# A change to a kernel

A Trainium2 kernel in Tile for eight cores. Each change is traced through the code before it is run; then its result is given, and at the end why.

## The inputs

From the reference program:

~~~python
D_MODEL = 1024
BATCH = 1
SEQ = 512
DEPTH = 2
GRID_W = 64
CTX_LEN = 256
Q_BLOCK = 128
ROPE_THETA = 10000.0
EPS = 1e-6
N_MOD = 6
N_BRANCH = 3
CONV_DIM = 512
CONV_WIDTH = 31
MLA_HEADS = 8
MLA_Q_RANK = 384
MLA_KV_RANK = 256
MLA_NOPE = 64
MLA_ROPE = 32
MLA_V = 64
MLA_QK = MLA_NOPE + MLA_ROPE
GQA_HEADS = 8
GQA_KV_HEADS = 2
GQA_HEAD_DIM = 64
GQA_GROUP = GQA_HEADS // GQA_KV_HEADS
D_FF = 2816
FFN_CONV_WIDTH = 3
MLA_SCALE = MLA_QK ** -0.5
GQA_SCALE = GQA_HEAD_DIM ** -0.5
SECTION_WIDTHS = (2 * CONV_DIM, MLA_Q_RANK, MLA_KV_RANK, MLA_ROPE,
                  GQA_HEADS * GQA_HEAD_DIM, GQA_KV_HEADS * GQA_HEAD_DIM, GQA_KV_HEADS * GQA_HEAD_DIM,
                  N_BRANCH * D_MODEL)
IN_COLS = 2 * CONV_DIM + MLA_Q_RANK + MLA_KV_RANK + MLA_ROPE + (GQA_HEADS + 2 * GQA_KV_HEADS) * GQA_HEAD_DIM + N_BRANCH * D_MODEL
kernel_name = 'hybrid_conv_mla_gqa_dit_trunk'
~~~

The reference program's inputs, by name, type and shape, before any split over the cores:

~~~text
x: bfloat16 [1, 512, 1024]
c: bfloat16 [1, 1024]
ctx: bfloat16 [1, 256, 1024]
c_ctx: bfloat16 [1024]
w_mod: bfloat16 [2, 1024, 6144]
b_mod: bfloat16 [2, 6144]
g_norm1: bfloat16 [2, 1024]
g_norm2: bfloat16 [2, 1024]
w_in: bfloat16 [2, 1024, 5536]
b_gate: bfloat16 [2, 3072]
conv_dw_w: bfloat16 [2, 31, 512]
conv_dw_b: bfloat16 [2, 512]
conv_ln_g: bfloat16 [2, 512]
conv_ln_b: bfloat16 [2, 512]
w_conv_out: bfloat16 [2, 512, 1024]
g_q_a: bfloat16 [2, 384]
w_q_b: bfloat16 [2, 384, 768]
g_kv_a: bfloat16 [2, 256]
w_kv_b: bfloat16 [2, 256, 1024]
g_mla_q: bfloat16 [2, 96]
g_mla_k: bfloat16 [2, 96]
w_mla_o: bfloat16 [2, 512, 1024]
g_gqa_q: bfloat16 [2, 64]
g_gqa_k: bfloat16 [2, 64]
w_gqa_o: bfloat16 [2, 512, 1024]
w_out: bfloat16 [2, 1024, 1024]
w_up: bfloat16 [2, 1024, 5632]
ffn_dw_w: bfloat16 [2, 3, 5632]
ffn_dw_b: bfloat16 [2, 5632]
w_down: bfloat16 [2, 2816, 1024]
~~~

## The kernel

This version passes the check below.

~~~python
import ml_dtypes
import numpy as np
import concourse.bass as bass
from concourse import mybir
AF = mybir.ActivationFunctionType
ALU = mybir.AluOpType
AX = mybir.AxisListType
BF = mybir.dt.bfloat16
F32 = mybir.dt.float32
F16 = mybir.dt.float16
FR = mybir.dt.float32r
EIGHT = ("core_a", "core_b", "hbm")
EPS = 1e-6
FB = (128, 128, 96)
def input_shard_spec():
    last3 = (None, None, EIGHT)
    last2 = (None, EIGHT)
    return {
        "x": last3, "ctx": last3, "w_mod": last3, "b_mod": last2,
        "g_norm1": last2, "g_norm2": last2,
        "conv_dw_w": last3, "conv_dw_b": last2, "conv_ln_g": last2, "conv_ln_b": last2,
        "w_conv_out": last3,
        "w_mla_o": last3, "w_gqa_o": last3, "w_out": last3,
        "w_down": (None, EIGHT, None),
    }
def rope_tables(rot, rows, cols):
    nf = rot // 4
    inv = 1.0 / (10000.0 ** (np.arange(nf, dtype=np.float32) / nf))
    ar, ac = rows[:, None] * inv, cols[:, None] * inv
    ang = np.concatenate([ar, ar, ac, ac], axis=-1)
    return np.cos(ang).T, np.sin(ang).T
def build_consts():
    eye = np.eye(128, dtype=np.float32)
    sel = np.zeros((128, 2), np.float32)
    sel[0:64, 0] = 1.0
    sel[64:128, 1] = 1.0
    rows = np.repeat(np.arange(8), 64).astype(np.float32)
    cols = np.tile(np.arange(64), 8).astype(np.float32)
    own = np.zeros((8, 96, 192), np.float32)
    own[:, :32, 0:32] = 1.0
    own[:, :32, 64:128] = 1.0
    for rot, c0 in ((32, 0), (64, 64)):
        c, s = (a.T for a in rope_tables(rot, rows, cols))
        s = s.reshape(512, 2, 2, rot // 4) * np.array([-1.0, 1.0], np.float32)[None, None, :, None]
        own[:, 32:, c0:c0 + rot] = c.reshape(8, 64, rot)
        own[:, 32:, c0 + rot:c0 + 2 * rot] = s.reshape(8, 64, rot)
    return (np.concatenate([eye, sel], 1).astype(ml_dtypes.bfloat16), eye, own)
class Stream:
    def __init__(self, name, n, nt, cond):
        self.name, self.n, self.nt, self.cond = name, n, nt, cond
        self.nb = n // 128
        self.nh = n // 2
def kernel(tc, ins, outs):
    from contextlib import ExitStack
    with ExitStack() as es:
        K(tc, ins, outs, es).run()
class K:
    def __init__(self, tc, ins, outs, es):
        self.tc, self.nc, self.ins, self.outs = tc, tc.nc, ins, outs
        self.const = es.enter_context(tc.sbuf_pool(name="const", bufs=1))
        self.wp = es.enter_context(tc.sbuf_pool(name="wts", bufs=1))
        self.ex = es.enter_context(tc.sbuf_pool(name="exch", bufs=1))
        self.wk = es.enter_context(tc.sbuf_pool(name="work", bufs=1))
        self.wk2 = es.enter_context(tc.sbuf_pool(name="work2", bufs=2))
        self.wkb = es.enter_context(tc.sbuf_pool(name="workb", bufs=14))
        self.wkf = es.enter_context(tc.sbuf_pool(name="workf", bufs=8))
        self.pb = es.enter_context(tc.psum_pool(name="pbig", bufs=6))
        self.psm = es.enter_context(tc.psum_pool(name="psml", bufs=2))
        self.C = Stream("c", 256, 32, 1)
        self.X = Stream("x", 512, 64, 0)
        self.es = es
        self.nsem = 0
        self.dsts = {}
        self.view = {}
    def big(self, dtype=F32):
        return self.pb.tile([128, 512], F32, name="big")
    def small(self, dtype=F32, cols=512):
        return self.psm.tile([128, cols], dtype, name="sml")
    def dst(self, name, shape, dtype=F16):
        if name not in self.dsts:
            self.dsts[name] = self.ex.tile(shape, dtype, name=name)
        return self.dsts[name]
    def gather(self, out, in_, pat, rearr=False, sizes=None):
        cc = self.cc
        sem = cc.sems[self.nsem]
        self.nsem += 1
        kw = {"rearrange": pat, "sizes": sizes} if rearr else {"repeat": pat}
        inc = cc.remote_dma_broadcast_einops(out, in_, remote_sem=sem, **kw)
        cc.wait_inc(sem, inc, acquire=[out])
    def rsq(self, out, ssq, scale, n, P=128):
        nc = self.nc
        v = self.wk2.tile([128, 32], F32, name="rsqv")
        nc.vector.tensor_scalar(v[0:P, 0:n], ssq, scale, EPS, ALU.mult, ALU.add)
        nc.gpsimd.tensor_tensor(out, v[0:P, 0:n], self.nhalf[0:P, 0:n], ALU.pow)
    def setup(self):
        nc, ins, const = self.nc, self.ins, self.const
        self.pid = nc.sync.partition_id()
        c1n, eyen, ownn = build_consts()
        d1, de, self.do = (nc.inline_tensor(a, name=n) for a, n in ((c1n, "kc1"), (eyen, "kce"), (ownn, "kco")))
        self.c1 = const.tile([128, 130], BF, name="c1")
        nc.sync.dma_start(out=self.c1[:], in_=d1[:, :])
        self.ident = self.c1[:, 0:128]
        self.sel = const.tile([128, 2], F16, name="sel")
        nc.vector.tensor_copy(self.sel[:], self.c1[:, 128:130])
        self.selb = self.c1[:, 128:130]
        self.identh = const.tile([128, 128], F16, name="identh")
        nc.vector.tensor_copy(self.identh[:], self.ident)
        self.identf = const.tile([128, 128], F32, name="identf")
        nc.vector.tensor_copy(self.identf[:], self.ident)
        self.identr = const.tile([128, 128], FR, name="identr")
        nc.vector.tensor_copy(self.identr[:], self.ident)
        self.nhalf = const.tile([128, 32], F32, name="nhalf")
        nc.vector.memset(self.nhalf[:], -0.5)
        self.ones32 = const.tile([128, 1], F32, name="ones32")
        nc.vector.memset(self.ones32[:], 1.0)
        self.ones = const.tile([128, 1], BF, name="ones")
        nc.vector.memset(self.ones[:], 1.0)
        s1 = const.tile([32, 128], BF, name="s1")
        nc.sync.dma_start(out=s1[0:8, :], in_=ins["c"][0, :].rearrange("(k p) -> k p", p=128))
        nc.scalar.dma_start(out=s1[8:16, :], in_=ins["c_ctx"][:].rearrange("(k p) -> k p", p=128))
        nc.scalar.dma_start(out=s1[16:28, :], in_=ins["b_mod"][:, :].rearrange("l (k p) -> (l k) p", p=128))
        nc.scalar.dma_start(out=s1[28:30, :], in_=ins["g_norm1"][:, :])
        nc.scalar.dma_start(out=s1[30:32, :], in_=ins["g_norm2"][:, :])
        xin = self.wk.tile([128, 6, 128], BF, name="xin")
        nc.scalar.dma_start(out=xin[:, 0:2, :], in_=ins["ctx"][0].rearrange("(b p) c -> p b c", p=128))
        nc.scalar.dma_start(out=xin[:, 2:6, :], in_=ins["x"][0].rearrange("(b p) c -> p b c", p=128))
        self.wmod = {}
        self.plg = self.param_loads()
        next(self.plg)
        self.load_wmod(0, lambda: self.some_params(3))
        pt = self.small(BF, 1024)
        nc.tensor.transpose(pt[:, 0:32], s1[:, :], self.ident[0:32, 0:32])
        self.p1 = const.tile([128, 32], F32, name="p1")
        nc.vector.tensor_copy(self.p1[:], pt[:, 0:32])
        th = const.tile([128, 16], F32, name="thc")
        nc.scalar.activation(th[:], self.p1[:, 0:16], AF.Tanh, scale=0.5)
        sc = const.tile([128, 16], F32, name="scf")
        nc.vector.scalar_tensor_tensor(sc[:], th[:], 1.0, self.p1[:, 0:16], ALU.add, ALU.mult)
        self.sc = const.tile([128, 8, 2, 2], BF, name="sc")
        scv = sc[:].rearrange("p (s k) -> p k s", s=2)
        nc.vector.tensor_scalar(scv, scv, 0.5, None, ALU.mult)
        nc.vector.tensor_copy(self.sc[:, :, 0, :], scv)
        nc.vector.tensor_tensor(self.sc[:, :, 1, :], scv, self.sc[:, :, 0, :], ALU.subtract)
        self.xT = {}
        for S, b0 in ((self.C, 0), (self.X, 2)):
            px = self.small(BF, 1024)
            for b in range(S.nb):
                nc.tensor.transpose(px[:, b * 128:b * 128 + 128], xin[:, b0 + b, :], self.ident)
            xt = const.tile([128, S.n], F32, name="xT" + S.name)
            nc.vector.tensor_copy(xt[:], px[:, 0:S.n])
            self.xT[S.name] = xt
    def some_params(self, k):
        for _ in range(k):
            next(self.plg, None)
    def load_wmod(self, l, between=lambda: None):
        nc, ins = self.nc, self.ins
        w = self.wp.tile([128, 8, 768], BF, name="w_mod", tag="modup")
        if l:
            self.hold(w)
        src = ins["w_mod"][l].rearrange("(k p) c -> p k c", p=128)
        for k in range(0, 8, 2):
            nc.sync.dma_start(out=w[:, k:k + 2, :], in_=src[:, k:k + 2, :])
            between()
        self.wmod[l] = w
    def hold(self, tile):
        ap = tile[:]
        while len(ap.shape) > 2:
            ap = ap[:, 0]
        self.nc.gpsimd.memset(ap[0:1, 0:1], 0.0)
    def param_loads(self):
        nc, ins, const, pid = self.nc, self.ins, self.const, self.pid
        ld = nc.sync.dma_start
        self.s2 = s2 = const.tile([80, 128], BF, name="s2")
        nc.gpsimd.memset(s2[:], 0.0)
        self.s3 = s3 = const.tile([32, 128], BF, name="s3")
        nc.gpsimd.memset(s3[:], 0.0)
        self.gr = gr = const.tile([1, 2, 320], BF, name="grow")
        self.own = const.tile([96, 192], F32, name="own")
        yield
        ld(out=self.own[:], in_=self.do[bass.ds(pid, 1), :, :].rearrange("a p c -> (a p) c"))
        for nm, c0, w in (("g_mla_q", 0, 96), ("g_mla_k", 96, 96), ("g_gqa_q", 192, 64), ("g_gqa_k", 256, 64)):
            yield ld(out=gr[:, :, c0:c0 + w], in_=ins[nm][:, :].unsqueeze(0))
        yield ld(out=s2[12:18, :], in_=ins["g_q_a"][:, :].rearrange("l (b c) -> (l b) c", c=128))
        yield ld(out=s2[18:22, :], in_=ins["g_kv_a"][:, :].rearrange("l (b c) -> (l b) c", c=128))
        for l in range(2):
            yield ld(out=s3[16 * l:16 * l + 15, :], in_=ins["conv_dw_w"][l, 0:30, :].rearrange("(p q) c -> p (q c)", q=2))
            yield ld(out=s3[16 * l + 15:16 * l + 16, 0:64], in_=ins["conv_dw_w"][l, 30:31, :])
        for i, nm in enumerate(("conv_dw_b", "conv_ln_g", "conv_ln_b")):
            yield ld(out=s2[6 + 2 * i:8 + 2 * i, 0:64], in_=ins[nm][:, :])
        yield ld(out=s2[0:6, :], in_=ins["b_gate"][:, :].rearrange("l (b c) -> (l b) c", b=3)[:, bass.ds(pid * 128, 128)])
        for i in range(3):
            off = bass.ds(pid * 352 + 128 * i, FB[i])
            yield ld(out=s2[22 + 12 * i:34 + 12 * i, 0:FB[i]], in_=ins["ffn_dw_w"][:, :, :].rearrange("l t (h c) -> (l t h) c", h=2)[:, off])
            yield ld(out=s2[58 + 4 * i:62 + 4 * i, 0:FB[i]], in_=ins["ffn_dw_b"][:, :].rearrange("l (h c) -> (l h) c", h=2)[:, off])
    def setup2(self):
        nc, const = self.nc, self.const
        pt = self.small(BF, 1024)
        nc.tensor.transpose(pt[:, 0:80], self.s2[:, :], self.ident[0:80, 0:80])
        nc.tensor.transpose(pt[:, 80:112], self.s3[:, :], self.ident[0:32, 0:32])
        self.p2 = const.tile([128, 112], F32, name="p2")
        self.p2h = const.tile([128, 112], F32, name="p2h")
        nc.scalar.copy(self.p2[:], pt[:, 0:112])
        nc.scalar.copy(self.p2[64:128, 6:12], pt[0:64, 6:12])
        nc.gpsimd.tensor_scalar(self.p2h[:], self.p2[:], 0.5, None, ALU.mult)
        self.gb = const.tile([96, 2, 320], F32, name="gb")
        on = const.tile([1, 96], BF, name="onerow")
        nc.gpsimd.memset(on[:], 1.0)
        for l in range(2):
            pg = self.small()
            nc.tensor.matmul(pg[0:96, 0:320], on[:], self.gr[:, l, :], start=True, stop=True)
            nc.scalar.copy(self.gb[:, l, :], pg[0:96, 0:320])
    def setup0(self):
        nc, const = self.nc, self.const
        for br, P in (("m", 97), ("g", 65)):
            qk = self.dsts["qk" + br]
            nc.vector.tensor_copy(qk[P - 1:P, 1, :], self.ones32[P - 1:P, :].to_broadcast([1, 768]))
            nc.gpsimd.memset(self.dsts["v" + br][:], 1.0)
        self.y2 = {}
        for S in (self.C, self.X):
            y = const.tile([128, S.n + 32], F16, name="y2" + S.name)
            nc.gpsimd.memset(y[:], 0.0)
            self.y2[S.name] = y
    def P(self, l, nm, i=0, half=False, P=128):
        c = {"bg": 3 * l + i, "dwb": 6 + l, "lng": 8 + l, "lnb": 10 + l, "qa": 12 + 3 * l + i, "kva": 18 + 2 * l + i,
             "fw": 22 + i + 6 * l, "fb": 58 + i + 2 * l}[nm]
        t = self.p2h if half else self.p2
        return t[0:P, c:c + 1]
    def mods(self, l):
        nc = self.nc
        w = self.wmod[l]
        ps = self.small()
        for k in range(8):
            for b in range(6):
                nc.tensor.matmul(ps[:, 4 * b:4 * b + 4], w[:, k, 128 * b:128 * b + 128], self.sc[:, k].rearrange("p a s -> p (a s)"), start=(k == 0 and b == 0), stop=(k == 7 and b == 5))
        pay = self.wk.tile([128, 6, 2], F32, name="modpay")
        bm = self.p1[:, 16 + 6 * l:22 + 6 * l]
        pv = ps[:, 0:24].rearrange("p (b a s) -> p b a s", a=2, s=2)
        nc.vector.tensor_tensor(pay[:], pv[:, :, 0, :], bm.unsqueeze(2).to_broadcast([128, 6, 2]), ALU.add)
        nc.vector.tensor_tensor(pay[:], pv[:, :, 1, :], pay[:], ALU.add)
        allm = self.dst(f"modall{l}", [128, 8, 12], F32)
        self.gather(allm[:], pay[:].rearrange("p b s -> p (b s)"), "R p f -> S p R f")
        if not hasattr(self, "vpid"):
            self.vpid = nc.vector.partition_id()
        m = self.const.tile([128, 6, 2], F32, name=f"mod{l}")
        view = allm[:].rearrange("p r f -> p (r f)").rearrange("p (j r s) -> p j r s", r=8, s=2)
        nc.vector.tensor_copy(m[:].unsqueeze(2), view[:, :, bass.ds(self.vpid, 1), :])
        A = self.const.tile([128, 2, 2], F32, name=f"modA{l}")
        for i, (j, g) in enumerate(((1, 28), (4, 30))):
            nc.vector.tensor_scalar(A[:, i, :], m[:, j, :], 1.0, self.p1[:, g + l:g + l + 1], ALU.add, ALU.mult)
        g1h = self.const.tile([128, 2], F32, name=f"g1h{l}")
        nc.vector.tensor_scalar(g1h[:], m[:, 2, :], 0.5, None, ALU.mult)
        self.mod[l] = m, A, g1h
    def wtile(self, name, shape, hold=True, tag=None):
        t = self.W[name] = self.wp.tile(shape, BF, name=name, tag=tag or name)
        if hold:
            self.hold(t)
        return t
    def win(self, l):
        return self.ins["w_in"][l].rearrange("(k p) c -> p k c", p=128)
    def weights_a(self, l, hold):
        nc, ins = self.nc, self.ins
        lat = self.wtile("w_lat", [128, 8, 1440], hold)
        for k in range(0, 8, 2):
            nc.sync.dma_start(out=lat[:, k:k + 2, :], in_=self.win(l)[:, k:k + 2, 1024:2464])
            if l == 0:
                self.some_params(4)
        if l == 0:
            self.some_params(99)
        wqb = self.wtile("w_qb", [128, 3, 768], hold)
        nc.sync.dma_start(out=wqb[:], in_=ins["w_q_b"][l].rearrange("(k p) c -> p k c", p=128))
        wkvb = self.wtile("w_kvb", [128, 2, 1024], hold)
        nc.sync.dma_start(out=wkvb[:], in_=ins["w_kv_b"][l].rearrange("(k p) c -> p k c", p=128))
    def weights_b(self, l, hold):
        nc, pid = self.nc, self.pid
        glu = self.wtile("w_glu", [128, 8, 128], hold)
        for h in range(2):
            nc.sync.dma_start(out=glu[:, :, 64 * h:64 * h + 64], in_=self.win(l)[:, :, bass.ds(pid * 64 + 512 * h, 64)])
    def weights_c(self, l):
        nc, ins, pid = self.nc, self.ins, self.pid
        g = self.wtile("w_gate", [128, 8, 384])
        for b in range(3):
            nc.sync.dma_start(out=g[:, :, 128 * b:128 * b + 128], in_=self.win(l)[:, :, bass.ds(pid * 128 + 2464 + 1024 * b, 128)])
        wc = self.wtile("w_co", [128, 8, 128])
        for h in range(2):
            nc.sync.dma_start(out=wc[64 * h:64 * h + 64], in_=ins["w_conv_out"][l].rearrange("(k p) c -> p k c", p=64))
        wo = self.wtile("w_o", [128, 8, 128])
        nc.sync.dma_start(out=wo[0:64], in_=ins["w_mla_o"][l].rearrange("(k p) c -> p k c", p=64))
        nc.sync.dma_start(out=wo[64:128], in_=ins["w_gqa_o"][l].rearrange("(k p) c -> p k c", p=64))
        wout = self.wtile("w_out", [128, 8, 128])
        nc.sync.dma_start(out=wout[:], in_=ins["w_out"][l].rearrange("(k p) c -> p k c", p=128))
    def weights_d(self, l):
        nc, ins, pid = self.nc, self.ins, self.pid
        up = self.wtile("w_up", [128, 8, 2, 352], True, "modup")
        src = ins["w_up"][l].rearrange("(k p) c -> p k c", p=128)
        for k in range(0, 8, 4):
            for h in range(2):
                nc.sync.dma_start(out=up[:, k:k + 4, h, :], in_=src[:, k:k + 4, bass.ds(pid * 352 + 2816 * h, 352)])
        dn = self.wtile("w_dn", [128, 3, 1024])
        for i in range(3):
            nc.sync.dma_start(out=dn[0:FB[i], i, :], in_=ins["w_down"][l, 128 * i:128 * i + FB[i], :])
    def diags(self, l):
        diag = self.W["diag"] = self.wp.tile([128, 16, 64], BF, name="diag")
        for q in range(2):
            self.nc.vector.tensor_tensor(
                diag[64 * q:64 * q + 64],
                self.ident[64 * q:64 * q + 64, 64 * q:64 * q + 64].unsqueeze(1).to_broadcast([64, 16, 64]),
                self.p2h[64 * q:64 * q + 64, 80 + 16 * l:96 + 16 * l].unsqueeze(2).to_broadcast([64, 16, 64]), ALU.mult)
    def norm_stats(self, S):
        nc = self.nc
        xt = self.xT[S.name]
        sq = self.wkb.tile([128, 512], BF, name="sq", tag="wb")
        nc.scalar.activation(sq[:, 0:S.n], xt[:], AF.Square)
        ps = self.small()
        for b in range(S.nb):
            nc.tensor.matmul(ps[:, b:b + 1], sq[:, 128 * b:128 * b + 128], self.ones[:], start=True, stop=True)
        pay = self.wk.tile([128, S.nb], F32, name="stpay" + S.name)
        nc.vector.tensor_copy(pay[:], ps[:, 0:S.nb])
        st = self.dst("st" + S.name, [128, 8, S.nb], F32)
        self.gather(st[:], pay[:], "R p f -> S p R f")
    def bcast(self, ps, rb, n, P=128, M=128):
        for b in range(n):
            self.nc.tensor.matmul(ps[0:M, 128 * b:128 * b + 128], rb[:, b:b + 1].to_broadcast([128, M]), self.ident, start=True, stop=True)
    def norm_apply(self, l, S, which):
        nc = self.nc
        xt = self.xT[S.name]
        st = self.dsts["st" + S.name]
        ssq = self.wk2.tile([128, 4], F32, name="ssq")
        nc.vector.tensor_reduce(ssq[:, 0:S.nb], st[:].rearrange("p r b -> p b r"), AX.X, ALU.add)
        r = self.wk2.tile([128, 4], F32, name="rbf")
        self.rsq(r[:, 0:S.nb], ssq[:, 0:S.nb], 1.0 / 1024, S.nb)
        rb = self.wk2.tile([128, 2, 4], BF, name="rbn")
        nc.vector.tensor_copy(rb[:, 0, 0:S.nb], r[:, 0:S.nb])
        nc.vector.tensor_tensor(rb[:, 1, 0:S.nb], r[:, 0:S.nb], rb[:, 0, 0:S.nb], ALU.subtract)
        bc = self.big()
        for b in range(S.nb):
            for i in range(2):
                nc.tensor.matmul(bc[:, 128 * b:128 * b + 128], rb[:, i, b:b + 1].to_broadcast([128, 128]), self.ident, start=(i == 0), stop=(i == 1))
        t = self.wkf.tile([128, 512], F32, name="nt", tag="wf")
        m, A, _ = self.mod[l]
        nc.vector.scalar_tensor_tensor(t[:, 0:S.n], xt[:], A[:, which, S.cond:S.cond + 1], bc[:, 0:S.n], ALU.mult, ALU.mult)
        bias = m[:, 3 * which, S.cond:S.cond + 1]
        if which:
            h = self.wk.tile([128, S.n], F16, name="hown" + S.name)
            nc.scalar.activation(h[:], t[:, 0:S.n], AF.Identity, bias=bias)
            return h[:]
        o = 0 if S.cond else 32
        hv = self.hpay[:, :, :, o:o + S.nt]
        tv = t[:, 0:S.n].rearrange("p (s c) -> p s c", s=8)
        nc.scalar.activation(hv[:, :, 0, :], tv, AF.Identity, bias=bias)
        nc.vector.scalar_tensor_tensor(hv[:, :, 1, :], tv, bias, hv[:, :, 0, :], ALU.add, ALU.subtract)
        return hv[:, :, 0, :]
    def rope_gains(self, l):
        nc = self.nc
        self.tab = {}
        for nm, g0, nope, rot, c0 in (("mq", 0, 64, 32, 0), ("mk", 96, 64, 32, 0), ("gq", 192, 0, 64, 64), ("gk", 256, 0, 64, 64)):
            d = nope + rot
            g = self.gb[:, l, g0:g0 + d]
            C = self.wk.tile([96, d], F32, name="tc" + nm)
            if nope:
                nc.gpsimd.tensor_copy(C[:, 0:nope], g[:, 0:nope])
            nc.gpsimd.tensor_tensor(C[:, nope:d], g[:, nope:d], self.own[:, c0:c0 + rot], ALU.mult)
            Sn = self.wk.tile([96, rot], F32, name="ts" + nm)
            sv = Sn[:].rearrange("p (a h f) -> p a h f", a=2, h=2)
            ov = self.own[:, c0 + rot:c0 + 2 * rot].rearrange("p (a h f) -> p a h f", a=2, h=2)
            gv = g[:, nope:d].rearrange("p (a h f) -> p a h f", a=2, h=2)
            for h in range(2):
                nc.gpsimd.tensor_tensor(sv[:, :, h, :], ov[:, :, h, :], gv[:, :, 1 - h, :], ALU.mult)
            self.tab[nm] = (C, Sn)
    def rope(self, out, src, nm, nh, nope):
        nc = self.nc
        C, Sn = self.tab[nm]
        d = C.shape[1]
        rot = d - nope
        nc.vector.tensor_tensor(out, src, C[:].unsqueeze(1).to_broadcast([96, nh, d]), ALU.mult)
        sw = self.wkf.tile([96, 512], F32, name="sw", tag="wf")
        f = rot // 4
        wv = sw[:, 0:nh * rot].rearrange("p (n a h f) -> p n a h f", n=nh, a=2, h=2)
        sv = Sn[:].rearrange("p (a h f) -> p a h f", a=2, h=2)
        xv = src[:, :, nope:d].rearrange("p n (a h f) -> p n a h f", a=2, h=2)
        for h in range(2):
            nc.vector.tensor_tensor(wv[:, :, :, h, :], xv[:, :, :, 1 - h, :], sv[:, :, h, :].unsqueeze(1).to_broadcast([96, nh, 2, f]), ALU.mult)
        nc.vector.tensor_tensor(out[:, :, nope:d], out[:, :, nope:d], sw[:, 0:nh * rot].rearrange("p (n r) -> p n r", n=nh), ALU.add)
    def qkv(self, l):
        nc, W = self.nc, self.W
        ht = self.dsts["ht"]
        w = W["w_lat"]
        T = 96
        def sec(c0, wd):
            ps = self.big()
            for k in range(8):
                for i in range(2):
                    nc.tensor.matmul(ps[0:T, 0:wd], ht[:, k, i, :], w[:, k, c0:c0 + wd], start=(k == 0 and i == 0), stop=(k == 7 and i == 1))
            return ps
        pqa, pkva = sec(0, 384), sec(384, 288)
        ms = self.wk.tile([T, 32], F32, name="ms")
        rs = self.wk.tile([T, 32], F32, name="rs")
        ep = self.wk.tile([T, 32], F32, name="ep")
        sq = [self.wkf.tile([T, 512], F32, name="sqt", tag="wf") for _ in range(2)]
        def rsqrt(a, b):
            nc.vector.tensor_scalar(ep[:, a:b], ms[:, a:b], EPS, None, ALU.add)
            nc.gpsimd.tensor_tensor(rs[:, a:b], ep[:, a:b], self.nhalf[0:T, a:b], ALU.pow)
        nc.scalar.activation(sq[0][:, 0:384], pqa[0:T, 0:384], AF.Square, scale=384 ** -0.5, accum_out=ms[:, 0:1])
        nc.scalar.activation(sq[1][:, 0:256], pkva[0:T, 0:256], AF.Square, scale=256 ** -0.5, accum_out=ms[:, 1:2])
        nc.scalar.activation(sq[1][:, 256:288], pkva[0:T, 256:288], AF.Square, scale=96 ** -0.5, accum_out=ms[:, 2:3])
        rsqrt(0, 2)
        la = self.wk.tile([T, 640], F32, name="latn")
        nc.scalar.activation(la[:, 0:384], pqa[0:T, 0:384], AF.Identity, scale=rs[:, 0:1])
        nc.vector.tensor_scalar(la[:, 384:640], pkva[0:T, 0:256], rs[:, 1:2], None, ALU.mult)
        kr = self.wk.tile([T, 32], F32, name="krt")
        Ck, Sk = self.tab["mk"]
        nc.vector.tensor_tensor(kr[:], pkva[0:T, 256:288], Ck[:, 64:96], ALU.mult)
        ksw = self.wk.tile([T, 32], F32, name="ksw")
        q4 = lambda ap: ap.rearrange("p (a h f) -> p a h f", a=2, h=2)
        for h in range(2):
            nc.vector.tensor_tensor(q4(ksw[:])[:, :, h, :], q4(pkva[0:T, 256:288])[:, :, 1 - h, :], q4(Sk[:])[:, :, h, :], ALU.mult)
        nc.vector.tensor_tensor(kr[:], kr[:], ksw[:], ALU.add)
        yield "kr"
        pgk, pgq = sec(1184, 256), sec(672, 512)
        vp = self.wk.tile([T, 8, 64], F16, name="vpay", tag="vpay", bufs=2)
        nc.scalar.copy(vp[:].rearrange("p (a g) c -> p a g c", a=2), pgk[0:T, 128:256].rearrange("p (a c) -> p a c", a=2).unsqueeze(2).to_broadcast([T, 2, 4, 64]))
        self.gather(self.dsts["vg"][:, :, 64:128], vp[:], "R (b p) S c -> S (R p) b c", True, dict(p=16))
        pt = self.big()
        for j in range(5):
            nc.tensor.transpose(pt[:, T * j:T * j + T], la[:, 128 * j:128 * j + 128], self.identf[0:T, 0:T])
        l32 = self.wk.tile([128, 5, T], F32, name="l32")
        lh = self.wk.tile([128, 2, 5, T], F16, name="lath")
        for nm, a, e in (("qa", 0, 3), ("kva", 3, 5)):
            gl = self.p2[:, 12 + 3 * l:15 + 3 * l] if nm == "qa" else self.p2[:, 18 + 2 * l:20 + 2 * l]
            nc.vector.tensor_tensor(l32[:, a:e], pt[:, a * T:e * T].rearrange("p (j t) -> p j t", t=T), gl.unsqueeze(2).to_broadcast([128, e - a, T]), ALU.mult)
        nc.scalar.copy(lh[:, 0], l32[:])
        nc.vector.tensor_tensor(lh[:, 1], l32[:], lh[:, 0], ALU.subtract)
        yield "lat"
        wq, wkv = W["w_qb"], W["w_kvb"]
        pq, pk = [], []
        for b in range(2):
            ps = self.big()
            for j in range(3):
                for i in range(2):
                    nc.tensor.matmul(ps[0:T, 0:384], lh[:, i, j, :], wq[:, j, 384 * b:384 * b + 384], start=(j == 0 and i == 0), stop=(j == 2 and i == 1))
            pq.append(ps[0:T, 0:384].rearrange("p (h d) -> p h d", d=96))
        for b in range(2):
            ps = self.big()
            for j in range(2):
                for i in range(2):
                    nc.tensor.matmul(ps[0:T, 0:512], lh[:, i, 3 + j, :], wkv[:, j, 512 * b:512 * b + 512], start=(j == 0 and i == 0), stop=(j == 1 and i == 1))
            pk.append(ps[0:T, 0:512].rearrange("p (h d) -> p h d", d=128))
        yield "up"
        nc.scalar.activation(sq[0][:, 0:512], pgq[0:T, 0:512], AF.Square, scale=0.125)
        nc.vector.tensor_reduce(ms[:, 20:28], sq[0][:, 0:512].rearrange("p (h d) -> p h d", d=64), AX.X, ALU.add)
        nc.scalar.activation(sq[1][:, 0:128], pgk[0:T, 0:128], AF.Square, scale=0.125)
        nc.vector.tensor_reduce(ms[:, 28:30], sq[1][:, 0:128].rearrange("p (h d) -> p h d", d=64), AX.X, ALU.add)
        rsqrt(20, 30)
        tq = self.wkf.tile([T, 8, 64], F32, name="tgq", tag="wf")
        tk = self.wk.tile([T, 2, 64], F32, name="tgk")
        trq = self.wkf.tile([T, 8, 64], FR, name="trgq", tag="wf")
        trk = self.wk.tile([T, 2, 64], FR, name="trgk")
        self.rope(tk[:], pgk[0:T, 0:128].rearrange("p (h d) -> p h d", d=64), "gk", 2, 0)
        nc.vector.tensor_tensor(trk[:], tk[:], rs[:, 28:30].unsqueeze(2).to_broadcast([T, 2, 64]), ALU.mult)
        self.rope(tq[:], pgq[0:T, 0:512].rearrange("p (h d) -> p h d", d=64), "gq", 8, 0)
        nc.vector.tensor_tensor(trq[:], tq[:], rs[:, 20:28].unsqueeze(2).to_broadcast([T, 8, 64]), ALU.mult)
        def tr(src, h, d, ps, c):
            nc.tensor.matmul(ps[0:d, c * T:c * T + T], src[:, h, :], self.identr[0:T, 0:T], start=True, stop=True)
        gp = self.wk.tile([64, 8, 2, T], FR, name="gpay", tag="rsc")
        ps = self.big()
        for h in range(2):
            tr(trk, h, 64, ps, h)
        nc.scalar.copy(gp[:, :, 1, :].rearrange("p (a g) c -> p a g c", a=2), ps[0:64, 0:2 * T].rearrange("p (a c) -> p a c", a=2).unsqueeze(2).to_broadcast([64, 2, 4, T]))
        for b in range(2):
            ps = self.big()
            for h in range(4):
                tr(trq, 4 * b + h, 64, ps, h)
            nc.scalar.copy(gp[:, 4 * b:4 * b + 4, 0, :], ps[0:64, 0:4 * T].rearrange("p (h c) -> p h c", h=4))
        self.gather(self.dsts["qkg"][0:64], gp[:], "R d S s (b p) -> S d s (b R p)", True, dict(p=16))
        yield "gqa"
        for b in range(2):
            s = self.wkf.tile([T, 512], F32, name="sqt", tag="wf")
            s = s[:, 0:384].rearrange("p (h d) -> p h d", d=96)
            nc.scalar.activation(s, pq[b], AF.Square, scale=96 ** -0.5)
            nc.vector.tensor_reduce(ms[:, 4 + 4 * b:8 + 4 * b], s, AX.X, ALU.add)
        for b in range(2):
            s = self.wkf.tile([T, 512], F32, name="sqt", tag="wf")
            s = s[:, 0:256].rearrange("p (h d) -> p h d", d=64)
            nc.scalar.activation(s, pk[b][:, :, 0:64], AF.Square, scale=96 ** -0.5)
            nc.vector.tensor_reduce(ms[:, 12 + 4 * b:16 + 4 * b], s, AX.X, ALU.add)
        nc.vector.tensor_scalar(ms[:, 12:20], ms[:, 12:20], ms[:, 2:3], None, ALU.add)
        rsqrt(4, 20)
        vp = self.wk.tile([T, 8, 64], F16, name="vpay", tag="vpay", bufs=2)
        for b in range(2):
            nc.scalar.copy(vp[:, 4 * b:4 * b + 4, :], pk[b][:, :, 64:128])
        self.gather(self.dsts["vm"][:, :, 0:64], vp[:], "R (b p) S c -> S (R p) b c", True, dict(p=16))
        trm, trm2 = [], []
        for b in range(2):
            t = self.wkf.tile([T, 4, 96], F32, name="tmq", tag="wf")
            self.rope(t[:], pq[b], "mq", 4, 64)
            o = self.wkf.tile([T, 4, 96], FR, name="trmq", tag="wf")
            nc.vector.tensor_tensor(o[:], t[:], rs[:, 4 + 4 * b:8 + 4 * b].unsqueeze(2).to_broadcast([T, 4, 96]), ALU.mult)
            trm.append(o)
        for b in range(2):
            t = self.wkf.tile([T, 4, 64], F32, name="tmk", tag="wf")
            nc.vector.tensor_tensor(t[:], pk[b][:, :, 0:64], Ck[:, 0:64].unsqueeze(1).to_broadcast([T, 4, 64]), ALU.mult)
            o = self.wkf.tile([T, 4, 96], FR, name="trmk", tag="wf")
            r = rs[:, 12 + 4 * b:16 + 4 * b].unsqueeze(2)
            nc.vector.tensor_tensor(o[:, :, 0:64], t[:], r.to_broadcast([T, 4, 64]), ALU.mult)
            nc.vector.tensor_tensor(o[:, :, 64:96], kr[:].unsqueeze(1).to_broadcast([T, 4, 32]), r.to_broadcast([T, 4, 32]), ALU.mult)
            trm2.append(o)
        yield "mla"
        mp = self.wk.tile([96, 8, 2, T], FR, name="mlapay", tag="rsx")
        for i, src in enumerate((trm, trm2)):
            for b in range(2):
                ps = self.big()
                for h in range(4):
                    tr(src[b], h, 96, ps, h)
                nc.scalar.copy(mp[:, 4 * b:4 * b + 4, i, :], ps[0:96, 0:4 * T].rearrange("p (h c) -> p h c", h=4))
        self.gather(self.dsts["qkm"][0:96], mp[:], "R d S s (b p) -> S d s (b R p)", True, dict(p=16))
    def att_max(self, S, br):
        nc = self.nc
        n, nb = S.n, S.nb
        P = 96 if br == "m" else 64
        qk = self.dsts["qk" + br]
        q0 = 0 if S.cond else 256
        mx = self.wk2.tile([128, 4, 2], F32, name="mx")
        parts = ((0, 256),) if S.cond else ((0, 384), (384, 768))
        for b in range(nb):
            for j, (a, e) in enumerate(parts):
                ps = self.big()
                nc.tensor.matmul(ps[:, 0:e - a], qk[0:P, 0, q0 + 128 * b:q0 + 128 * b + 128], qk[0:P, 1, a:e], start=True, stop=True)
                nc.vector.reduce_max(mx[:, b, j:j + 1], ps[:, 0:e - a], axis=AX.X)
        nm = self.wk2.tile([128, 4], BF, name="nm")
        if len(parts) == 2:
            nc.vector.tensor_tensor(mx[:, 0:nb, 0], mx[:, 0:nb, 0], mx[:, 0:nb, 1], ALU.max)
        nc.vector.tensor_scalar(nm[:, 0:nb], mx[:, 0:nb, 0], -1.0, None, ALU.mult)
        pm = self.small()
        for b in range(nb):
            nc.tensor.matmul(pm[P:P + 1, 128 * b:128 * b + 128], nm[:, b:b + 1], self.ident, start=True, stop=True, tile_position=(0, P))
        nc.scalar.copy(qk[P:P + 1, 0, q0:q0 + n], pm[P:P + 1, 0:n])
    def att_main(self, S, br, opay):
        nc = self.nc
        n = S.n
        scale = 96 ** -0.5 if br == "m" else 64 ** -0.5
        qk, va = self.dsts["qk" + br], self.dsts["v" + br]
        q0, nk = (0, 256) if S.cond else (256, 768)
        q = qk[:, 0, q0:q0 + n]
        po = self.big()
        nch = nk // 128
        for b in range(nch):
            ps = self.big()
            nc.tensor.matmul(ps[:, 0:n], qk[:, 1, 128 * b:128 * b + 128], q, start=True, stop=True)
            p = self.wkb.tile([128, 512], BF, name="p", tag="wb")
            nc.scalar.activation(p[:, 0:n], ps[:, 0:n], AF.Exp, scale=scale)
            nc.tensor.matmul(po[:, 0:n], va[:, b, :], p[:, 0:n], start=(b == 0), stop=(b == nch - 1))
        o0, s0 = (0, 64) if br == "m" else (64, 0)
        rc = self.wkf.tile([128, 512], F32, name="rc", tag="wf")
        nc.vector.reciprocal(rc[o0:o0 + 64, 0:n], po[s0:s0 + 64, 0:n])
        perm = lambda ap: ap.rearrange("p (b r t) -> p b r t", r=8, t=16)
        nc.vector.tensor_tensor(opay[o0:o0 + 64, :].rearrange("p (r b t) -> p b r t", r=8, t=16),
                                perm(po[o0:o0 + 64, 0:n]), perm(rc[o0:o0 + 64, 0:n]), ALU.mult)
    def proj(self, ps, w, c0, M, h, n):
        for k in range(8):
            self.nc.tensor.matmul(ps[0:M, 0:n], w[:, k, c0:c0 + M], h[:, k, :], start=(k == 0), stop=(k == 7))
    def conv_glu(self, l, S, h):
        nc, W = self.nc, self.W
        n, nh = S.n, S.nh
        ps = self.big()
        self.proj(ps, W["w_glu"], 0, 128, h, n)
        th = self.wkb.tile([64, 512], F16, name="gth", tag="wb")
        nc.scalar.activation(th[:, 0:n], ps[64:128, 0:n], AF.Tanh, scale=0.5)
        y = self.y2[S.name]
        nc.vector.scalar_tensor_tensor(y[0:64, 15:15 + n], th[:, 0:n], 1.0, ps[0:64, 0:n], ALU.add, ALU.mult)
        nc.vector.tensor_copy(y[64:128, 14:14 + n], y[0:64, 15:15 + n])
    def conv_taps(self, l, S):
        nc, W = self.nc, self.W
        n, nh = S.n, S.nh
        y = self.y2[S.name]
        pc = [self.big(), self.big()]
        for t in range(16):
            for hf in range(2):
                nc.tensor.matmul(pc[hf][64 * hf:64 * hf + 64, 0:nh], W["diag"][:, t, :], y[:, 2 * t + nh * hf:2 * t + nh * hf + nh], start=(t == 0), stop=(t == 15))
        yb = self.wk.tile([128, nh], F16, name="yb" + S.name)
        sq = self.wk2.tile([128, 256], BF, name="ysq")
        for hf in range(2):
            sl = slice(64 * hf, 64 * hf + 64)
            nc.scalar.activation(yb[sl, :], pc[hf][sl, 0:nh], AF.Identity, bias=self.P(l, "dwb")[sl, :])
            nc.scalar.activation(sq[sl, 0:nh], pc[hf][sl, 0:nh], AF.Square, bias=self.P(l, "dwb")[sl, :])
        st = self.small()
        hb = nh // 128
        for i, (t, sel) in enumerate(((yb, self.sel), (sq, self.selb))):
            for b in range(hb):
                c = i * S.nb + 2 * b
                nc.tensor.matmul(st[:, c:c + 2], t[:, 128 * b:128 * b + 128], sel, start=True, stop=True)
        pay = self.wk.tile([128, 2 * S.nb], F32, name="lnpay" + S.name)
        nc.vector.tensor_copy(pay[:], st[:, 0:2 * S.nb])
        sa = self.dst("ln" + S.name, [128, 8, 2 * S.nb], F32)
        self.gather(sa[:], pay[:], "R p f -> S p R f")
        return yb
    def conv_b(self, l, S, yb):
        nc = self.nc
        n, nh, nb = S.n, S.nh, S.nb
        hb = nh // 128
        sa = self.dsts["ln" + S.name]
        s = self.wk2.tile([128, 8], F32, name="lns")
        nc.vector.tensor_reduce(s[:, 0:2 * nb], sa[:].rearrange("p r b -> p b r"), AX.X, ALU.add)
        mu = self.wk2.tile([128, 4], F32, name="lnmu")
        nc.vector.tensor_scalar(mu[:, 0:nb], s[:, 0:nb], -1.0 / 512, None, ALU.mult)
        mq = self.wk2.tile([128, 4], F32, name="lnmq")
        nc.vector.tensor_tensor(mq[:, 0:nb], mu[:, 0:nb], mu[:, 0:nb], ALU.mult)
        va = self.wk2.tile([128, 4], F32, name="lnva")
        nc.vector.scalar_tensor_tensor(va[:, 0:nb], s[:, nb:2 * nb], 1.0 / 512, mq[:, 0:nb], ALU.mult, ALU.subtract)
        nc.vector.tensor_scalar(va[:, 0:nb], va[:, 0:nb], 0.0, None, ALU.max)
        r = self.wk2.tile([128, 4], F32, name="lnr")
        self.rsq(r[:, 0:nb], va[:, 0:nb], 1.0, nb)
        rb = self.wk2.tile([128, 8], F16, name="lnrb")
        nc.vector.tensor_copy(rb[:, 0:nb], r[:, 0:nb])
        nc.vector.tensor_tensor(rb[:, nb:2 * nb], r[:, 0:nb], mu[:, 0:nb], ALU.mult)
        bc = self.big()
        for i in range(2):
            for hf in range(2):
                for b in range(hb):
                    c = i * nb + 2 * b + hf
                    nc.tensor.matmul(bc[64 * hf:64 * hf + 64, i * nh + 128 * b:i * nh + 128 * b + 128], rb[:, c:c + 1].to_broadcast([128, 64]), self.identh, start=True, stop=True)
        t = self.wkf.tile([128, 512], F32, name="lnt", tag="wf")
        nc.vector.tensor_tensor(t[:, 0:nh], yb[:], bc[:, 0:nh], ALU.mult)
        nc.vector.tensor_tensor(t[:, 0:nh], t[:, 0:nh], bc[:, nh:2 * nh], ALU.add)
        v = self.wkf.tile([128, 512], F32, name="lnv", tag="wf")
        nc.vector.tensor_scalar(v[:, 0:nh], t[:, 0:nh], self.P(l, "lng", half=True), self.P(l, "lnb", half=True), ALU.mult, ALU.add)
        th = self.wkf.tile([128, 512], F32, name="lnth", tag="wf")
        nc.scalar.activation(th[:, 0:nh], v[:, 0:nh], AF.Tanh)
        ypay = self.wk.tile([128, nh], F16, name="ypay" + S.name)
        nc.vector.scalar_tensor_tensor(ypay[:], th[:, 0:nh], 1.0, v[:, 0:nh], ALU.add, ALU.mult)
        ya = self.dst("y" + S.name, [128, 8, nh])
        self.gather(ya[:], ypay[:], "R p c -> S p R c")
    def gates(self, l, S, h):
        nc = self.nc
        n = S.n
        T = self.wk.tile([128, 3, n], F16, name="gate" + S.name, tag="gate" + S.name)
        for b in range(3):
            ps = self.big()
            self.proj(ps, self.W["w_gate"], 128 * b, 128, h, n)
            nc.scalar.activation(T[:, b, :], ps[:, 0:n], AF.Tanh, scale=0.5, bias=self.P(l, "bg", b, True))
        return T
    def merge_a(self, l, S, T):
        nc, W = self.nc, self.W
        n, nh = S.n, S.nh
        ya = self.dsts["y" + S.name]
        pc = [self.big(), self.big()]
        for k in range(8):
            for hf in range(2):
                sl = slice(64 * hf, 64 * hf + 64)
                nc.tensor.matmul(pc[hf][:, 0:nh], W["w_co"][sl, k, :], ya[sl, k, :], start=(k == 0), stop=(k == 7))
        u = self.wk.tile([128, n], F16, name="mu0" + S.name)
        for hf in range(2):
            nc.vector.scalar_tensor_tensor(u[:, nh * hf:nh * hf + nh], T[:, 0, nh * hf:nh * hf + nh], 1.0, pc[hf][:, 0:nh], ALU.add, ALU.mult)
        return u
    def merge(self, l, S, T, u0):
        nc, W = self.nc, self.W
        n = S.n
        oa = self.view["o" + S.name]
        u = [u0] + [self.wkb.tile([128, 512], F16, name=f"mu{i}", tag="wb") for i in range(2)]
        po = [self.big(), self.big()]
        for k in range(8):
            for i in range(2):
                sl = slice(64 * i, 64 * i + 64)
                nc.tensor.matmul(po[i][:, 0:n], W["w_o"][sl, k, :], oa[sl, k, :], start=(k == 0), stop=(k == 7))
        for i in range(2):
            nc.vector.scalar_tensor_tensor(u[1 + i][:, 0:n], T[:, 1 + i, :], 1.0, po[i][:, 0:n], ALU.add, ALU.mult)
        nc.vector.tensor_tensor(u[1][:, 0:n], u[1][:, 0:n], u[2][:, 0:n], ALU.add)
        mp = self.wk.tile([128, n], F16, name="mpay" + S.name)
        nc.vector.tensor_tensor(mp[:], u[0][:, 0:n], u[1][:, 0:n], ALU.add)
        self.gather(self.view["m" + S.name], mp[:], "R p c -> S p R c")
    def outproj(self, l, S):
        nc = self.nc
        n = S.n
        ps = self.big()
        self.proj(ps, self.W["w_out"], 0, 128, self.view["m" + S.name], n)
        xt = self.xT[S.name]
        nc.vector.scalar_tensor_tensor(xt[:], ps[:, 0:n], self.mod[l][2][:, S.cond:S.cond + 1], xt[:], ALU.mult, ALU.add)
    def ffn(self, l, S, h):
        nc, W = self.nc, self.W
        n = S.n
        up, dn = W["w_up"], W["w_dn"]
        F = self.wk.tile([128, 3, n], F16, name="F" + S.name, tag="gate" + S.name)
        for i, M in enumerate(FB):
            cs = []
            for hf in range(2):
                half = hf == 1
                ps = self.big()
                for k in range(8):
                    nc.tensor.matmul(ps[0:M, 0:n], up[:, k, hf, 128 * i:128 * i + M], h[:, k, :], start=(k == 0), stop=(k == 7))
                w = [self.P(l, "fw", 12 * i + 2 * t + hf, half, M) for t in range(3)]
                c = self.wkf.tile([128, 512], F32, name=f"cv{hf}", tag="wf")
                nc.scalar.activation(c[0:M, 0:n], ps[0:M, 0:n], AF.Identity, scale=w[1], bias=self.P(l, "fb", 4 * i + hf, half, M))
                nc.vector.scalar_tensor_tensor(c[0:M, 1:n], ps[0:M, 0:n - 1], w[0], c[0:M, 1:n], ALU.mult, ALU.add)
                nc.vector.scalar_tensor_tensor(c[0:M, 0:n - 1], ps[0:M, 1:n], w[2], c[0:M, 0:n - 1], ALU.mult, ALU.add)
                cs.append(c)
            th = self.wkb.tile([128, 512], F16, name="fth", tag="wb")
            nc.scalar.activation(th[0:M, 0:n], cs[1][0:M, 0:n], AF.Tanh)
            nc.vector.scalar_tensor_tensor(cs[1][0:M, 0:n], th[0:M, 0:n], 1.0, cs[1][0:M, 0:n], ALU.add, ALU.mult)
            nc.vector.tensor_tensor(F[0:M, i, :], cs[0][0:M, 0:n], cs[1][0:M, 0:n], ALU.mult)
        rp = self.wk.tile([128, 8, n], F16, name="rspay" + S.name, tag="rs" + S.name)
        for j in range(8):
            ps = self.big()
            for i, M in enumerate(FB):
                nc.tensor.matmul(ps[:, 0:n], dn[0:M, i, 128 * j:128 * j + 128], F[0:M, i, :], start=(i == 0), stop=(i == 2))
            if j % 2:
                nc.vector.tensor_copy(rp[:, j, :], ps[:, 0:n])
            else:
                nc.scalar.copy(rp[:, j, :], ps[:, 0:n])
        self.gather(self.view["rs" + S.name], rp[:], "R p S c -> S p R c", True)
    def ffn_res(self, l, S):
        nc = self.nc
        n = S.n
        ra = self.view["rs" + S.name]
        ps = self.big()
        for k in range(8):
            nc.tensor.matmul(ps[:, 0:n], self.identh[:], ra[:, k, :], start=(k == 0), stop=(k == 7))
        xt = self.xT[S.name]
        nc.vector.scalar_tensor_tensor(xt[:], ps[:, 0:n], self.mod[l][0][:, 5, S.cond:S.cond + 1], xt[:], ALU.mult, ALU.add)
    def declare(self):
        C, X = self.C, self.X
        for l in range(2):
            self.dst(f"modall{l}", [128, 8, 12], F32)
        self.dst("ht", [128, 8, 2, 96])
        self.dst("qkm", [97, 2, 768], FR)
        self.dst("qkg", [65, 2, 768], FR)
        self.dst("vm", [128, 6, 128])
        self.dst("vg", [128, 6, 128])
        self.hpay = self.wk.tile([128, 8, 2, 96], F16, name="hpay")
        self.mod = {}
        for S in (C, X):
            self.dst("st" + S.name, [128, 8, S.nb], F32)
            e1, e2 = (self.dst(f"e{i}" + S.name, [128, 8, S.n]) for i in range(2))
            self.view["h1" + S.name] = self.view["rs" + S.name] = e1[:]
            self.view["o" + S.name] = self.view["h2" + S.name] = e2[:]
            self.view["m" + S.name] = e1[:]
            self.dst("ln" + S.name, [128, 8, 2 * S.nb], F32)
            self.dst("y" + S.name, [128, 8, S.nh])
    def run(self):
        tc, nc = self.tc, self.nc
        self.declare()
        with tc.collective(replica_groups=[list(range(8))], shared_outs=[t[:] for t in self.dsts.values()], sems=47) as cc:
            self.cc = cc
            self.setup()
            for l in range(2):
                self.layer(l)
            X = self.X
            xb = self.wk.tile([128, 512], BF, name="xb")
            nc.vector.tensor_copy(xb[:], self.xT["x"][:])
            pt = self.small(BF, 1024)
            for b in range(4):
                nc.tensor.transpose(pt[:, 128 * b:128 * b + 128], xb[:, 128 * b:128 * b + 128], self.ident)
            op = self.wk.tile([128, 4, 128], BF, name="op")
            nc.vector.tensor_copy(op[:], pt[:, 0:512].rearrange("p (b c) -> p b c", c=128))
            oa = self.dst("oa", [128, 4, 1024], BF)[:] if False else self.view["o" + X.name].bitcast(BF).rearrange("p r c -> p (r c)").rearrange("p (b c) -> p b c", b=4)
            self.gather(oa, op[:], "R p b c -> S p b (R c)")
        nc.sync.dma_start(out=self.outs[0][0].rearrange("(b p) c -> p b c", p=128), in_=oa)
    def layer(self, l):
        C, X = self.C, self.X
        SS = [C, X]
        full = SS if l == 0 else [X]
        for S in SS:
            self.norm_stats(S)
        if l == 0:
            self.W = {}
            self.mods(0)
            self.weights_a(0, False)
            self.weights_b(0, False)
            self.setup0()
        H = {S.name: self.norm_apply(l, S, 0) for S in SS}
        self.gather(self.dsts["ht"][:], self.hpay[:], "R p S i c -> S p R i c", True)
        for S in full:
            self.gather(self.view["h1" + S.name], H[S.name], "R p a c -> S p R (a c)")
        self.weights_c(l)
        if l == 0:
            self.setup2()
        self.rope_gains(l)
        self.diags(l)
        h1 = {S.name: self.view["h1" + S.name] for S in full}
        q = self.qkv(l)
        self.until(q, "lat")
        for S in full:
            self.conv_glu(l, S, h1[S.name])
        self.until(q, "up")
        yb = {}
        for S in full:
            yb[S.name] = self.conv_taps(l, S)
        self.until(q, "gqa")
        T = {}
        T[X.name] = self.gates(l, X, h1[X.name])
        self.until(q, "mla")
        if l == 0:
            T[C.name] = self.gates(l, C, h1[C.name])
        self.until(q, None)
        if l == 0:
            self.load_wmod(1)
        for S in full:
            self.conv_b(l, S, yb[S.name])
        op = {S.name: self.wk.tile([128, S.n], F16, name="opay" + S.name) for S in full}
        u = {}
        self.att_max(X, "g")
        if l == 0:
            self.att_max(C, "g")
        self.att_main(X, "g", op[X.name])
        if l == 0:
            self.att_main(C, "g", op[C.name])
            self.att_max(C, "m")
        self.att_max(X, "m")
        if l == 0:
            self.mods(1)
            self.att_main(C, "m", op[C.name])
            self.gather(self.view["o" + C.name], op[C.name][:], "R p c -> S p R c")
        self.att_main(X, "m", op[X.name])
        self.gather(self.view["o" + X.name], op[X.name][:], "R p c -> S p R c")
        for S in full:
            u[S.name] = self.merge_a(l, S, T[S.name])
        self.weights_d(l)
        for S in full:
            self.merge(l, S, T[S.name], u[S.name])
        for S in full:
            self.outproj(l, S)
            self.norm_stats(S)
        for S in full:
            h = self.norm_apply(l, S, 1)
            self.gather(self.view["h2" + S.name], h, "R p c -> S p R c")
        if l == 0:
            self.weights_a(1, True)
            self.weights_b(1, True)
        for S in full:
            self.ffn(l, S, self.view["h2" + S.name])
        for S in full:
            self.ffn_res(l, S)
    def until(self, gen, mark):
        for m in gen:
            if m == mark:
                break
~~~

## The check

Each version is built for the chip and then run in the instruction-level simulator with its race detector on. The run must end, and the outputs must be finite and agree with the reference within bounds. A version can fail by a data race, a semaphore race, a deadlock, NaN or inf, wrong values, a read of memory that it has not written, or a refusal by the build. The simulator fills memory that was never written with NaN and refuses most reads of bytes that still belong to an earlier tile. Tile gives a tile its slot at its first write; tiles of one tag take their slots in the order in which the code first writes them, while other ready work may be reordered; a deadlock over slots is found when the kernel is built. The race detector takes semaphore waits and drains, with what follows from them, as order. Queue order serves between TensorE's matmuls and transposes, except in the row-tile case below; on another engine it does not order a compute instruction's write after an earlier compute instruction's read, whatever the distance. It also counts as data races, when nothing orders them, two engines on one PSUM bank and 32-partition quadrant, reads included; two matmuls from different row tiles of one tiling mode into one bank and quadrant; and two Pool instructions in which different Q7 cores both read or both write the same 16 partitions, the cores being counted from each operand's start partition. A wait on an engine's compute instruction covers its earlier compute instructions. Most reads of SBUF or PSUM bytes last written under another tensor's name are refused, padding included.

## Change 1, to the kernel above

~~~diff
--- before.py
+++ after.py
@@ -738,6 +738,8 @@
         self.declare()
         with tc.collective(replica_groups=[list(range(8))], shared_outs=[t[:] for t in self.dsts.values()], sems=47) as cc:
             self.cc = cc
+            ms = tc.manual_schedule(engines={mybir.EngineType.Pool, mybir.EngineType.SP})
+            ms.__enter__()
             self.setup()
             for l in range(2):
                 self.layer(l)
@@ -751,6 +753,7 @@
             nc.vector.tensor_copy(op[:], pt[:, 0:512].rearrange("p (b c) -> p b c", c=128))
             oa = self.dst("oa", [128, 4, 1024], BF)[:] if False else self.view["o" + X.name].bitcast(BF).rearrange("p r c -> p (r c)").rearrange("p (b c) -> p b c", b=4)
             self.gather(oa, op[:], "R p b c -> S p b (R c)")
+            ms.__exit__(None, None, None)
         nc.sync.dma_start(out=self.outs[0][0].rearrange("(b p) c -> p b c", p=128), in_=oa)
     def layer(self, l):
         C, X = self.C, self.X
~~~

### Trace

1. The diff, in order.
   - Hunk 1 adds `ms = tc.manual_schedule(engines={Pool, SP})` and `ms.__enter__()` inside the collective, before `self.setup()`.
   - Hunk 2 adds `ms.__exit__(None, None, None)` after the last gather, before the collective closes and before the output DMA.
   - No tile, shape, tag, bank or gather semaphore index changes. By its name, the call makes Pool and SP take instructions in code order while PE, ACT and DVE stay reorderable. Its body is not printed.

2. Names. The new local `ms` in `run` does not meet the `ms` tile in `qkv`, which is another function's local. `mybir` is imported. Nothing inside the block returns early, so the exit is reached. The generated waits still come from tile accesses, and no printed line turns them off.

3. What could a fixed order break? Data edges point backward in code. Only a slot wait can point forward: a first write needing a slot whose old tile is still read by later code. A cycle then needs that later reader to sit behind a Pool or SP instruction which needs the first write.

4. Holds on Pool, with bufs=1. `load_wmod(1)` takes `modup` after `mods(0)` has read `w_mod[0]`, earlier in code. `weights_d(0)` takes it after `mods(1)`. `weights_d(1)` takes it after `ffn(0)`. `weights_a(1)` and `weights_b(1)` follow `qkv(0)` and `conv_glu`. `weights_c(1)` follows `gates`, `merge_a`, `merge` and `outproj` of layer 0. Every reader comes first, so no hold waits forward, and the SP loads behind each hold follow in the same order.

5. `pbig` has 6 slots. At "up", `pgk, pgq, pq0, pq1, pk0, pk1` are live: all six. `conv_taps` is called next and wants `pc = [self.big(), self.big()]`. The readers of `pgk` and `pgq` come later, in the "gqa" part. This is a real forward slot wait: the taps for C need two banks from code below them.

6. Does Pool close a cycle there? `conv_taps` ends in the `ln` gather, and below it comes `rsqrt(20, 30)` with its Pool `pow`. If the gather sits on Pool (its engine is not printed), the pow stays behind it, and the gather needs the taps. So a reader of `pgk` or `pgq` that needs `rs[:, 20:30]` would lock.

7. Those readers are two ACT Squares and `rope(tk, pgk)`, `rope(tq, pgq)`. In `rope`, `src` is multiplied by `C` and `Sn` only; the `rs` factor is applied afterwards on `tk` and `tq` in SBUF. The earlier `vp` copy needs no rs either. `C` and `Sn` are Pool writes from `rope_gains`, above the taps. The banks are therefore freed without the pow.

8. Could `wf` (8 slots) block those ropes? `sqt` x2, `sw`, `tq`, `sw`, `trq` make six, in order, and `conv_taps` takes no `wf` tile. The first five suffice before `trq`, the first of these to need the pow. After the ropes the C taps run, their ACT reads free the banks, the X taps run, both gathers go, and then the pow. Layer 1 repeats this with X alone.

9. The other Pool pow consumers that hold banks: `pqa` and `pkva` need `rsqrt(0, 2)`, which is traced before `pgk`. At that point what Pool has behind it, such as the earlier gathers, holds, `p2h` and gains, needs no banks from below. The mla ropes read `pq` and `pk` without rs; `gates(X)` runs with two free banks and queues no Pool work.

10. `wk` and `wk2` tiles. `rsqv` with bufs=2 is written and read in one call. The gain tables of layer 1 wait for layer-0 readers, all above. `gpay` and `rspayc` share `rsc`, `mlapay` and `rspayx` share `rsx`, alternating in code order with their gathers in between.

11. SP. The parameter loads are interleaved with `w_mod` and `w_lat`, and `some_params(99)` drains the generator before `setup2`. `p2h` on Pool waits on loads already above it. The DMAs into `s2` follow its Pool memset.

12. Gathers between cores. All eight cores run one program with one order. A destination such as `e1` is regathered only after code-earlier readers (h1, then m, then rs). `sems[self.nsem]` gives each gather its own semaphore as before. Where the ready signals are queued is not shown.

13. Weighing. The riskiest place is step 5's forward wait across the `ln` gather, now ahead of the pow on Pool. It is closed by `nc.vector.tensor_tensor(out, src, C[:]...)`, which reads the bank without `rs`. What remains is unseen builder behaviour with ready signals or a nested schedule block; its form would be a deadlock. The forecast is a pass.

Verdict before the run: it passes the check (chance of passing: 75 in 100).

### Result

The version passed the check.

## Why change 1 passed

A near version deadlocked:

~~~text
concourse.bass_interp.DeadlockException: Deadlock detected!
Tile big_587 (needed by I-589, InstMatmult from kernel.py::577) is waiting for a slot of tag 'big' (without tag= or offset=, a tile's tag is its name) of pool 'pbig' (bufs=6); all of that tag's slots are held by big_487, big_504, big_563, big_570, big_577, big_582.
If the tiles on a line above must be live at the same time, raise bufs= for their tag or give some of them another tag.
Core 0, ins I-590, InstMatmult from kernel.py::577 deadlocked waiting for instruction I-589, InstMatmult from kernel.py::577 to start in instruction I-590
[cut]
~~~

From that version to this one:

~~~diff
--- before.py
+++ after.py
@@ -739,5 +739,5 @@
         with tc.collective(replica_groups=[list(range(8))], shared_outs=[t[:] for t in self.dsts.values()], sems=47) as cc:
             self.cc = cc
-            ms = tc.manual_schedule()
+            ms = tc.manual_schedule(engines={mybir.EngineType.Pool, mybir.EngineType.SP})
             ms.__enter__()
             self.setup()
~~~

At the mark "up" six `big` tiles are live in `pbig` (bufs=6): `pgk`, `pgq`, two `pq` and two `pk`. `conv_taps` is traced next, and its `pc = [self.big(), self.big()]` needs slots that only readers further down the code release.

The near version's bare `manual_schedule()` failed there. Its message matches by count: 16 matmuls per `sec` separate big_487 from big_504. Six per `pq` and four per `pk` give 563, 570, 577, 582 and then 587, the first `pc` tile: the second takes 588, and I-589 is the first tap matmul. The bare call names no engines; its body is not printed, and the message fits ACT and DVE also being in code order. Then the Square and `rope` reads of `pgq` and `pgk` stay behind the ACT reads of the taps and the DVE copy of their statistics, which need the missing slots.

The passing version lists only Pool and SP, so those reads may move ahead. Pool's order does not hold them back: `rope` reads the banks through `nc.vector.tensor_tensor(out, src, C[:]...)`, and `rs`, from the Pool `pow`, is applied afterwards to `tk` and `tq` in SBUF. `C` and `Sn` are written on Pool above the taps.

The deciding rule, from the message and the code: neither a first write waiting for a slot nor work that depends on that write may precede, on a fixed queue, the work that leads to that slot's release. The near failure is a build deadlock, so no program reaches a chip. The simulator pass settles nothing about the chip.

The trace in hindsight. The forecast was right. Steps 5 to 8 decided it: six live banks, the forward wait for two more, and bank readers free of the `pow`. Recounted, the `wf` writes in that part are two `sqt`, `sw`, `tq`, `sw` and `trq`, six of 8. Among them `trq` is the first to need the `pow`; `trk`, which needs it earlier, is a `wk` tile.

Steps 1, 6 and 12 rested on lines left out: the body of `manual_schedule`, the engine of the gather, and where ready signals are queued. The result settles that these, with Pool and SP fixed, make no deadlock the check finds. The trace left implicit that fixing ACT and DVE too would close the cycle.

To carry over. When a change fixes code order on chosen engines, find each place where a tag's slots are all live and a further tile of that tag is written first. Then check that the readers releasing a slot do not sit, on a fixed engine, behind work that needs that new tile.
